# A change to a kernel

A Trainium2 kernel in raw Bass for eight cores. Each change is traced through the code before it is run; then its result is given, and at the end why.

## The inputs

From the reference program:

~~~python
D_MODEL = 1024
BATCH = 16
SEQ = 256
DEPTH = 1
DEC_BATCH = 8
DEC_SEQ = 1024
GRID_W = 64
CHUNK = 64
EPS = 1e-6
N_MOD = 9
D_FF = 2816
GLA_HEADS = 4
GLA_DK = 128
GLA_DV = 256
GLA_LOWRANK = 16
GLA_TAU = 16.0
GLA_QK = GLA_HEADS * GLA_DK
GLA_V = GLA_HEADS * GLA_DV
SSD_HEADS = 16
SSD_HEAD_DIM = 64
SSD_GROUPS = 2
SSD_STATE = 128
SSD_INNER = SSD_HEADS * SSD_HEAD_DIM
SSD_BC = SSD_GROUPS * SSD_STATE
SSD_CONV_DIM = SSD_INNER + 2 * SSD_BC
CONV_K = 3
D_MIX = GLA_V + SSD_INNER
IN_SIZES = (GLA_QK, GLA_QK, GLA_V, GLA_V, GLA_LOWRANK, GLA_LOWRANK,
            SSD_INNER, SSD_CONV_DIM, SSD_HEADS, SSD_HEADS)
N_IN = sum(IN_SIZES)
def setup_inputs(seed: int = 0) -> dict:
    key = jax.random.key(seed)
    ks = jax.random.split(key, 32)
    f32 = jnp.float32
    nrm = lambda k, shape, scale: jax.random.normal(k, shape, f32) * scale
    dt0 = jnp.exp(jax.random.uniform(ks[20], (DEPTH, 2, SSD_HEADS), f32,
                                     math.log(1e-3), math.log(1e-1)))
    return {
        'x_prompt': nrm(ks[0], (BATCH, SEQ, D_MODEL), 1.0),
        'x_sample': nrm(ks[1], (DEC_BATCH, DEC_SEQ, D_MODEL), 1.0),
        'state_gla': nrm(ks[2], (DEC_BATCH, DEPTH, 2, GLA_HEADS, GLA_DK, GLA_DV), 1.0),
        'state_ssd': nrm(ks[3], (DEC_BATCH, DEPTH, 2, SSD_HEADS, SSD_HEAD_DIM, SSD_STATE), 0.1),
        'c': nrm(ks[4], (DEC_BATCH, D_MODEL), 1.0),
        'c_ctx': nrm(ks[5], (D_MODEL,), 1.0),
        'norm_ffn1': 1.0 + nrm(ks[6], (DEPTH, D_MODEL), 0.02),
        'norm_mix': 1.0 + nrm(ks[7], (DEPTH, D_MODEL), 0.02),
        'norm_ffn2': 1.0 + nrm(ks[8], (DEPTH, D_MODEL), 0.02),
        'w_mod': nrm(ks[9], (DEPTH, D_MODEL, N_MOD * D_MODEL), 0.5 * D_MODEL ** -0.5),
        'b_mod': nrm(ks[10], (DEPTH, N_MOD * D_MODEL), 0.02),
        'ffn1_w_in': nrm(ks[11], (DEPTH, D_MODEL, 2 * D_FF), D_MODEL ** -0.5),
        'ffn1_w_out': nrm(ks[12], (DEPTH, D_FF, D_MODEL), D_FF ** -0.5),
        'ffn2_w_in': nrm(ks[13], (DEPTH, D_MODEL, 2 * D_FF), D_MODEL ** -0.5),
        'ffn2_w_out': nrm(ks[14], (DEPTH, D_FF, D_MODEL), D_FF ** -0.5),
        'w_in': nrm(ks[15], (DEPTH, D_MODEL, N_IN), D_MODEL ** -0.5),
        'gla_w_a2': nrm(ks[16], (DEPTH, 2, GLA_LOWRANK, GLA_QK), GLA_LOWRANK ** -0.5),
        'gla_b_a': nrm(ks[17], (DEPTH, 2, GLA_QK), 0.1),
        'gla_norm_w': 1.0 + nrm(ks[18], (DEPTH, GLA_DV), 0.02),
        'conv_w': nrm(ks[19], (DEPTH, CONV_K, CONV_K, SSD_CONV_DIM), 1.0 / CONV_K),
        'conv_b': nrm(ks[21], (DEPTH, SSD_CONV_DIM), 0.02),
        'dt_bias': dt0 + jnp.log(-jnp.expm1(-dt0)),
        'a_log': jnp.log(jax.random.uniform(ks[22], (DEPTH, 2, SSD_HEADS), f32, 1.0, 16.0)),
        'd_skip': 1.0 + nrm(ks[23], (DEPTH, SSD_HEADS), 0.1),
        'ssd_norm_w': 1.0 + nrm(ks[24], (DEPTH, SSD_INNER), 0.02),
        'w_out': nrm(ks[25], (DEPTH, D_MIX, D_MODEL), D_MIX ** -0.5),
        'final_norm': 1.0 + nrm(ks[26], (D_MODEL,), 0.02),
    }
~~~

## The kernel

This version passes the check below. Parts that the changes do not touch are left out, as marked.

~~~python
import contextlib
import numpy as np
import concourse.bass as bass
import concourse.mybir as mybir
from concourse.bass_utils import run_bass_kernel_spmd
F32 = mybir.dt.float32
BF16 = mybir.dt.bfloat16
AF = mybir.ActivationFunctionType
ALU = mybir.AluOpType
D = 1024
TOK = 1536
NCH = 12
# ... lines 13 to 18 left out
class Signals:
# ... lines 20 to 30 left out
    def inc(self, name, *key):
        return self._up(1, name, key)
    def dma(self, name, *key):
        return self._up(16, name, key)
    def at(self, name, *key):
        value = self.table[(name,) + key] if self.table else 1
        return self._sem(name), value
# ... lines 38 to 45 left out
    def take(self, b, kind, *key):
        before = self.last.get(b)
        self.last[b] = (kind,) + key
        self.noted[(kind,) + key] = b
        if before is None:
            return []
        name = self.freed[before[0]]
        sem, value = self.sig.at(name, *before[1:])
        if self.known.get(name, 0) >= value:
            return []
        self.known[name] = value
        return [(sem, value)]
    def ap(self, b):
        return self.ps[:, b * 512:(b + 1) * 512]
    def of(self, kind, *key):
        return self.ap(self.table[(kind,) + key] if self.table else 0)
# ... lines 62 to 64 left out
    def take(self, nelem, dt, align=512):
        self.off = (self.off + align - 1) // align * align
        o = self.base + self.off
        self.off += nelem * _esize(dt)
        assert self.off <= self.size, (self.off, self.size)
        return view(self.sb, o, nelem, dt)
# ... lines 71 to 92 left out
def program(table):
    nc = bass.Bass("TRN2", target_bir_lowering=False)
    def din(name, shape):
        return nc.dram_tensor(name, list(shape), F32, kind="ExternalInput").ap()
    def dout(name, shape):
        return nc.dram_tensor(name, list(shape), F32, kind="ExternalOutput").ap()
# ... lines 99 to 122 left out
    with contextlib.ExitStack() as es:
        sb = es.enter_context(nc.sbuf_tensor("SB", [128, SB_BYTES // 4], F32))
        ps = es.enter_context(nc.psum_tensor("PS", [128, 4096], F32))
        sig = Signals(nc, es, table.get("signals", {}))
        at, inc, dma = sig.at, sig.inc, sig.dma
        banks = Banks(ps, sig, table.get("banks", {}), {
            "rt": "cols", "mod": "modT", "x0": "xT0", "x1": "xT1", "ss": "rs_ln", "g": "sgt", "u": "actT", "o": "xres",
            "row": "bcT", "af": "afT", "dtp": "dt_raw", "q": "qT", "k": "kT", "kt": "kit", "vr": "rs",
            "gate": "gate_e", "d1": "Ek", "cF": "cF", "cB": "comb", "kv": "Sg", "po": "og",
            "ot": "oT", "xc": "pad", "cv": "xc", "xt0": "xtok0", "xt1": "xtok1", "bt": "btok", "cum": "cumS", "cb": "CB",
            "sin": "Sinit", "rec": "Srec", "sout": "stg", "bb": "eL", "yin": "yadd", "byf": "t1", "byb": "t2",
# ... lines 134 to 139 left out
        identF = cst[:, 0:128]
# ... lines 141 to 162 left out
        ARENA = SB_BYTES - arena0
# ... lines 164 to 174 left out
            def take(self, key, until):
                i = self.turn % NSLOT
                self.turn += 1
                before, self.until[i] = self.until[i], until
                self.noted[key] = i
                return i, ([at(*before)] if before else [])
            def of(self, key, k, ncol):
                i = self.past[key] if self.past else 0
                return view(sb, slot_off[i], k * ncol, BF16).rearrange("p (k c) -> p k c", k=k)
# ... lines 184 to 186 left out
        MA = Room(sb, arena0, ARENA)
        MM = Room(sb, o_mm, 20480)
# ... lines 189 to 194 left out
        dsk_bc = bcT[:, 1280:1296]
# ... lines 196 to 204 left out
        class Mix:
            def __init__(self, w, T0, NT, seqs, v, is2d):
# ... lines 207 to 263 left out
                self.padv = MA.take(6 * self.PADN, BF16).rearrange("p (j t) -> p j t", j=6)
                MM.off = 0
                self.Ss = [[MM.take(512, F32) for _ in range(2)] for _ in seqs]
                self.SM = MM.take(2 * 4 * NCK * 8, F32).rearrange("p (d k c h) -> p d k c h", d=2, k=4, c=NCK)
                MM_ph = MM.off
                self.diag = [[MM.take(128, BF16, 256) for _ in range(9)] for _ in range(2)]
                MA.off = MA_scan
# ... lines 271 to 284 stand in the diff
                self.rsd = MM.take(NCK, F32, 256)
                self.T_yn = [MM.take(512, BF16) for _ in range(2)]
                self.units = [(c, d, half) for c in range(NCK) for d in range(2) for half in range(2)]
            def tok(self, tl):
                return slice(self.T0 + tl * 512, self.T0 + (tl + 1) * 512)
            def chunk(self, c):
                return slice(self.T0 + c * 128, self.T0 + (c + 1) * 128)
# ... lines 292 to 307 left out
            def scan_chunk(self, si, d, i):
                cs = self.seqs[si][0]
# ... lines 310 to 314 left out
            def first(self, d, c):
                return any(init == "zero" and c == (cs[0] if d == 0 else cs[-1]) for cs, init, _ in self.seqs)
            def steps(self, i):
# ... lines 318 to 328 stand in the diff
        bc3 = lambda a: a.unsqueeze(2).to_broadcast([128, 8, 64])
        f128 = lambda a: a.rearrange("p (c f) -> p c f", f=128)
        f256 = lambda a: a.rearrange("p (c f) -> p c f", f=256)
        f8 = lambda a: a.rearrange("p (c h) -> p c h", h=8)
# ... lines 333 to 335 left out
        def pe_prog(e):
            def begin(kind, *key, bank=None):
                b = banks.next() if bank is None else bank
                for w in banks.take(b, kind, *key):
                    e.wait_ge(*w)
                return banks.ap(b)
# ... lines 342 to 492 left out
            def ssd(M, g):
# ... lines 494 to 522 left out
                BT, CT = M.xcBC[:, 0, :], M.xcBC[:, 1, :]
                n8 = NCK * 8
                for d in range(2):
                    cl = slice(d * 16 + 8 * g, d * 16 + 8 * g + 8)
                    bk = begin("cum", w, g, d)
                    if g == 0 and d == 0:
                        e.wait_ge(*at("dtal", w))
# ... lines 530 to 532 left out
                for c4 in range(NCK // 4):
                    bk = begin("cb", w, g, c4)
                    for cc in range(4):
                        o = slice((c4 * 4 + cc) * 128, (c4 * 4 + cc + 1) * 128)
                        ins = e.matmul(bk[:, cc * 128:(cc + 1) * 128], BT[:, o], CT[:, o], start=True, stop=True)
                    ins.then_inc(*inc("f_cb", w, g, c4))
                for si, (cs, init, oidx) in enumerate(M.seqs):
                    for d in range(2):
                        if init == "load":
# ... lines 542 to 553 stand in the diff
                    bb = begin("bb", w, g, u, bank=M.units.index(u) % 2)
                    e.matmul(bb.rearrange("p (h t) -> p h t", h=4), identB, negm[d], start=True, stop=False)
                    for h4 in range(4):
                        o_ = bb[:, h4 * 128:(h4 + 1) * 128]
                        e.matmul(o_, M.dtah[:, c, c0 + h4:c0 + h4 + 1].to_broadcast([128, 128]), TRIb[d],
                                 start=False, stop=False)
# ... lines 560 to 608 stand in the diff
                    for g in range(2):
                        bt = begin("yt%d" % g, w, c).bitcast(BF16)
# ... lines 611 to 620 left out
            e.transpose(bk[:, 128:248], rtB[0:120, :], identF[0:120, 0:120]).then_inc(*inc("f_rt"))
# ... lines 622 to 663 left out
        def act_prog(e):
# ... lines 665 to 675 left out
            def norm_mod(i):
                for t in range(3):
# ... lines 678 to 680 left out
                    for k in range(8):
                        e.wait_ge(*at("tm", i, t, k))
                        e.activation(hT[:, k, t * 512:(t + 1) * 512], tmp[(t * 8 + k) % 3], AF.Identity,
                                     bias=modT[:, 3 * i * 8 + k, grp(t):grp(t) + 1],
                                     scale=sclT[:, i, k, grp(t):grp(t) + 1]).then_inc(*inc("hT", i, t, k))
# ... lines 686 to 696 left out
            def gla(M, h):
# ... lines 698 to 729 left out
                for i in range(M.nstep):
                    for si, d, c, on in M.steps(i):
                        if M.first(d, c):
                            continue
                        if i == 0:
                            e.wait_ge(*at("wst", w, h, d))
                            e.wait_ge(*at("sg_ld%d" % d, w, h))
                            scale = M.egref(d, c)
                        else:
                            e.wait_ge(*at("Sg", w, h, si, d, i - 1))
                            scale = M.wst[:, d, c:c + 1]
# ... lines 741 to 757 left out
            def ssd(M, g):
# ... lines 759 to 765 left out
                for j in range(6):
                    ci = M.conv_channel(g, j)
                    for tl in range(NTL):
                        e.wait_ge(*at("f_cv", w, g, j, tl))
                        e.activation(M.xc(j)[:, tl * 512:(tl + 1) * 512], banks.of("cv", w, g, j, tl), AF.Silu,
                                     bias=colsB[:, 108 + ci:109 + ci]).then_inc(*inc("xc", w, g, j, tl))
                for c in range(1, NCK, 2):
                    e.wait_ge(*at("f_xt1", w, g, c))
                    e.copy(M.x_tok[:, c, :], banks.of("xt1", w, g, c).bitcast(BF16)[:, 0:512]) \
                        .then_inc(*inc("xtok1", w, g, c))
                n8 = NCK * 8
                for d in range(2):
                    bk = banks.of("cum", w, g, d)
                    e.wait_ge(*at("ncum", w, g, d))
                    e.activation(M.SM[:, d, 1], f8(bk[:, 0:n8]), AF.Exp)
                    e.activation(M.SM[:, d, 2], f8(bk[:, n8:2 * n8]), AF.Exp).then_inc(*inc("wend", w, g, d))
                    e.activation(M.SM[:, d, 3], f8(bk[:, 2 * n8:3 * n8]), AF.Exp).then_inc(*inc("cumS", w, g, d))
# ... lines 783 to 821 stand in the diff
                e.wait_ge(*at("f_x1", c))
                e.copy(xT[:, 4:8, c * 128:(c + 1) * 128],
# ... lines 824 to 828 left out
            e.activation(a_bc, a_bc, AF.Exp).then_inc(*inc("aexp"))
            for M in MIX:
                w = M.w
                e.wait_ge(*at("dt_raw", w))
# ... lines 833 to 838 stand in the diff
                    ssd(M, g)
                e.wait_ge(*at("sst", w))
                e.activation(M.sst, M.sst, AF.Ln, bias=EPS, scale=1.0 / 1024).then_inc(*inc("sln", w))
                e.wait_ge(*at("sln", w))
                e.activation(M.rsd, M.sst, AF.Exp, scale=-0.5).then_inc(*inc("rsd", w))
# ... lines 844 to 864 left out
        def dve_prog(e):
# ... lines 866 to 912 left out
            def gla(M, h):
                w, NCK, NTL = M.w, M.NCK, M.NTL
                def split(d, c4):
                    cs, lf = slice(c4 * 4, c4 * 4 + 4), M.T_l[(d * (NCK // 4) + c4) % 2]
# ... lines 917 to 928 left out
                for d in range(2):
                    for c4 in range(NCK // 4):
                        n = d * (NCK // 4) + c4
                        Eq, Ek, cs = M.T_Eq[n % 2], M.T_Ek[n % 2], slice(c4 * 4, c4 * 4 + 4)
# ... lines 933 to 948 left out
                for c4 in range(NCK // 4):
                    cs = slice(c4 * 4, c4 * 4 + 4)
# ... lines 951 to 961 left out
                for i in range(M.nstep):
                    for si, d, c, on in M.steps(i):
                        if not on:
                            continue
                        S, kv = M.Sg[si][d], banks.of("kv", w, h, si, d, i)[:, 0:256]
# ... lines 967 to 969 left out
                        else:
                            scale = M.egref(d, c) if i == 0 else M.wst[:, d, c:c + 1]
# ... lines 972 to 987 left out
            def ssd(M, g):
# ... lines 989 to 1007 left out
                for c4 in range(NCK // 4):
                    e.wait_ge(*at("f_bt", w, g, c4))
                    e.tensor_copy(M.B_tok[:, c4 * 4:c4 * 4 + 4, :],
                                  f128(banks.of("bt", w, g, c4).bitcast(BF16)[:, 0:512])).then_inc(*inc("btok", w, g, c4))
                n8 = NCK * 8
# ... lines 1013 to 1020 stand in the diff
                    for d in range(2):
                        if init == "zero":
                            e.memset(M.Ss[si][d], 0.0).then_inc(*inc("Szero", w, g, si, d))
# ... lines 1024 to 1098 stand in the diff
                e.tensor_tensor(M.sst, M.ssacc[:, 0:NCK], M.ssacc[:, NCK:2 * NCK], ALU.add).then_inc(*inc("sst", w))
                e.wait_ge(*at("rsd", w))
                for c in range(NCK):
                    for g in range(2):
                        if c > 0:
                            e.wait_ge(*at("f_yt%d" % g, w, c - 1))
                        e.scalar_tensor_tensor(M.T_yn[g], M.yz[g][:, c, :], M.rsd[:, c:c + 1],
                                               snw_bc[:, g * 512:(g + 1) * 512], ALU.mult, ALU.mult).then_inc(*inc("yn", w, c, g))
# ... lines 1107 to 1131 left out
            for n, (lo, hi) in enumerate(((0, 512), (512, 1024), (1024, 1360))):
                e.wait_ge(*at("f_row", n))
                e.tensor_copy(bcT[:, lo:hi], banks.of("row", n)[:, 0:hi - lo]).then_inc(*inc("bcT", n))
            e.wait_ge(*at("aexp"))
            e.tensor_scalar(a_bc, a_bc, -1.0, None, ALU.mult).then_inc(*inc("a_bc"))
            for d in range(2):
                e.tensor_scalar(negm[d], TRI[d].unsqueeze(1).to_broadcast([128, 4, 128]), -1.0, 30000.0, ALU.add, ALU.mult)
            for M in MIX:
                w, NCK = M.w, M.NCK
                for d in range(2):
                    for tl in range(M.NTL):
                        e.wait_ge(*at("f_af", w, d, tl))
                        e.tensor_copy(M.afT[d][0:16, tl * 512:(tl + 1) * 512], banks.of("af", w, d, tl)[0:16, :]) \
                            .then_inc(*inc("afT", w, d, tl))
                c32 = lambda a: a.unsqueeze(1).to_broadcast([128, NCK, 32])
                e.wait_ge(*at("f_dtp", w))
                e.tensor_tensor(M.dt, banks.of("dtp", w)[:, 0:NCK * 32].rearrange("p (c h) -> p c h", h=32), c32(dtb_bc),
                                ALU.add).then_inc(*inc("dt_raw", w))
                e.wait_ge(*at("dt", w))
                e.tensor_tensor(M.dta, M.dt, c32(a_bc), ALU.mult).then_inc(*inc("dta", w))
                e.wait_ge(*at("dta", w))
# ... lines 1153 to 1158 stand in the diff
                    ssd(M, g)
                ssd_out(M)
            norm_scale(2)
# ... lines 1162 to 1168 left out
        def pool_prog(e):
            def load(key, k, pieces, until):
# ... lines 1171 to 1176 left out
                for p in pieces:
                    n = p.shape[1]
                    e.dma_start(out=sv[:, :, o:o + n], in_=p.rearrange("(k p) c -> p k c", p=128)) \
                        .then_inc(*dma("slot%d" % i, key))
# ... lines 1181 to 1183 left out
            def ffn(i):
# ... lines 1185 to 1188 left out
                    if mod_after_in(i, b):
                        mod(mod_after_in(i, b))
                for m in range(8):
# ... lines 1192 to 1197 stand in the diff
                    load(("wo", M.w, part, blk), nk, [w_out[row0:row0 + nk * 128, blk * ncol:(blk + 1) * ncol]],
                         ("f_o", 1, M.w, part, (blk + 1) * (ncol // 128) - 1, M.NTL - 1))
            def gate_weight(M, h):
# ... lines 1201 to 1208 left out
            for M in MIX:
# ... lines 1210 to 1224 left out
                        wout(M, h, h * 256, 2)
                for g in range(2):
                    load(("X", w, g), 8, [w_in[:, 4128 + g * 512:4128 + (g + 1) * 512]], ("f_xc", w, g, 3, NTL - 1))
# ... lines 1228 to 1234 stand in the diff
            e.dma_start(out=rtA[0:120, :], in_=rt[0:120, :]).then_inc(*dma("consts", 1))
            e.dma_start(out=rtB[0:120, :], in_=rt[120:240, :]).then_inc(*dma("consts", 2))
            for c in range(NCH):
# ... lines 1238 to 1240 left out
                e.dma_start(out=stage[c % 2], in_=xin[c * 128:(c + 1) * 128, :]).then_inc(*dma("x%d" % (c % 2), c))
            e.wait_ge(*at("hT", 1, 2, 7))
            for n, (lo, src) in enumerate(((0, gnw), (256, snw), (1280, dsk), (1296, dtb), (1328, alog))):
                e.dma_start(out=rowtab[0:1, lo:lo + src.shape[1]], in_=src).then_inc(*dma("rows", n))
            for M in MIX:
                w = M.w
                for h in range(4):
                    for si, (cs, init, oidx) in enumerate(M.seqs):
                        for d in range(2):
                            if init == "load":
                                e.wait_ge(*at("comb", w, h, M.NCK // 4 - 1))
                                e.dma_start(out=M.Sg[si][d], in_=sg_in[d, h]).then_inc(*dma("sg_ld%d" % d, w, h))
                    for si, (cs, init, oidx) in enumerate(M.seqs):
                        for d in range(2):
                            if oidx is not None:
                                e.wait_ge(*at("Sfin", w, h, si, d))
                                e.dma_start(out=nsg_out[oidx, d, h], in_=M.Sg[si][d]).then_inc(*dma("nsg", w, h, si, d))
                for g in range(2):
# ... lines 1259 to 1267 stand in the diff
                        for d in range(2):
                            if oidx is not None:
# ... lines 1270 to 1276 stand in the diff
                e.dma_start(out=y_out[c * 128:(c + 1) * 128, :], in_=stage[c % 2]).then_inc(*dma("y%d" % (c % 2), c))
            e.wait_ge(*at("nsg", 0, 3, 1, 1))
            e.wait_ge(*at("nss", 0, 1, 1, 1, 3))
# ... lines 1280 to 1288 left out
def build():
    _, table = program({})
    nc, _ = program(table)
# ... lines 1292 to 1331 left out
def kernel(**inputs):
# ... lines 1333 to 1341 left out
    nss = np.zeros((16, 1, 2, 16, 64, 128), np.float32)
# ... lines 1343 to 1350 left out
~~~

## The check

Each version is built for the chip and then run in the instruction-level simulator with its race detector on. The run must end, and the outputs must be finite and agree with the reference within bounds. A version can fail by a data race, a semaphore race, a deadlock, NaN or inf, wrong values, a read of memory that it has not written, or a refusal by the build. The simulator fills memory that was never written with NaN and refuses most reads of bytes that still belong to an earlier tile. The race detector takes semaphore waits and drains, with what follows from them, as order. Queue order serves between TensorE's matmuls and transposes, except in the row-tile case below; on another engine it does not order a compute instruction's write after an earlier compute instruction's read, whatever the distance. It also counts as data races, when nothing orders them, two engines on one PSUM bank and 32-partition quadrant, reads included; two matmuls from different row tiles of one tiling mode into one bank and quadrant; and two Pool instructions in which different Q7 cores both read or both write the same 16 partitions, the cores being counted from each operand's start partition. A wait on an engine's compute instruction covers its earlier compute instructions. Most reads of SBUF or PSUM bytes last written under another tensor's name are refused, padding included.

## Change 1, to the kernel above

~~~diff
--- before.py
+++ after.py
@@ -271,14 +271,17 @@
                 self.Sstore = [c3(512) for _ in range(2)]
                 self.CB = c3(128, F32)
                 self.T_t1 = [MA.take(512, F32) for _ in range(2)]
-                self.T_t2 = MA.take(512, F32)
-                self.T_zs = MA.take(512, F32)
+                self.T_t2 = [MA.take(512, F32) for _ in range(2)]
                 self.T_junk = MA.take(512, F32)
                 MM.off = MM_ph
-                MM.take(1024, F32)
-                self.T_eL = [MM.take(128, F32) for _ in range(4)]
-                self.T_scr = [MM.take(128, BF16) for _ in range(4)]
-                self.T_xw = [MM.take(512, BF16) for _ in range(2)]
+                self.T_eL = [MM.take(512, F32).rearrange("p (h t) -> p h t", h=4) for _ in range(2)]
+                self.T_scr = [MM.take(512, BF16).rearrange("p (h t) -> p h t", h=4) for _ in range(2)]
+                self.T_xw = [[MM.take(512, BF16) for _ in range(2)] for _ in seqs]
+                spare = MM if is2d else MA
+                self.T_xd = spare.take(512, F32)
+                self.T_zs = [spare.take(512, F32) for _ in range(2)]
+                self.T_stg = [[] if is2d else [MA.take(512, F32) for _ in range(2)] for _ in seqs]
+                self.T_sin = [self.T_junk, self.T_t1[0]]
                 MA.off, MM.off = MA_ssd, 0
                 self.yT = MA.take(8 * NT, BF16).rearrange("p (j t) -> p j t", j=8)
                 self.sst = MM.take(NCK, F32, 256)
@@ -318,11 +321,10 @@
                 for si, (cs, init, oidx) in enumerate(self.seqs):
                     for d in range(2):
                         yield si, d, self.scan_chunk(si, d, i), init == "zero" or i < len(cs) - 1
-            def deferred(self, ui):
-                if ui < max(self.nstep - 1, 7) or ui % 4 != 3:
-                    return []
-                first = 0 if ui - 4 < max(self.nstep - 1, 7) else ui // 4
-                return list(range(first, ui // 4 + 1))
+            def out_slot(self, c):
+                return max(4 * c + 3, self.nstep - 1 + 2 * c)
+            def at_slot(self, ui, after):
+                return [c for c in range(self.NCK) if self.out_slot(c) + after == ui]
         MIX = [Mix(0, 0, 512, [([0, 1], "zero", 0), ([2, 3], "zero", 1)], 0, False),
                Mix(1, 512, 1024, [(list(range(8)), "load", None)], 1, True)]
         v3 = lambda a: a.rearrange("p (h q) -> p h q", h=8)
@@ -542,12 +544,12 @@
                             e.wait_ge(*at("ss_ld%d" % d, w, g))
                             bk = begin("sin", w, g, si, d)
                             for q in range(4):
-                                ins = e.transpose(bk[:, q * 128:(q + 1) * 128], M.T_junk[:, q * 128:(q + 1) * 128], identF)
+                                ins = e.transpose(bk[:, q * 128:(q + 1) * 128], M.T_sin[d][:, q * 128:(q + 1) * 128], identF)
                             ins.then_inc(*inc("f_sin", w, g, si, d))
                 misc = [0]
                 def next_misc():
                     misc[0] += 1
-                    return 2 + (misc[0] - 1) % 2
+                    return (2, 3, 7)[misc[0] % 3]
                 def st_A(u):
                     c, d, half = u
                     c0 = d * 16 + 8 * g + 4 * half
@@ -560,49 +562,57 @@
                         ins = e.matmul(o_, M.dtal[:, c, c0 + h4:c0 + h4 + 1].to_broadcast([128, 128]), TRIb[d],
                                        start=False, stop=(h4 == 3))
                     ins.then_inc(*inc("f_bb", w, g, u))
-                def st_C(c):
-                    gc = slice(c * 128, (c + 1) * 128)
-                    for d, kind in ((0, "byf"), (1, "byb")):
-                        e.wait_ge(*at("Sst", w, g, d, c))
-                        e.matmul(begin(kind, w, g, c, bank=next_misc()), CT[:, gc], M.Sstore[d][:, c, :],
-                                 start=True, stop=True).then_inc(*inc("f_" + kind, w, g, c))
+                def gate_z(c):
                     if c == 0:
                         e.wait_ge(*slots.landed(("Z", w, g)))
                     sZ = slots.of(("Z", w, g), 8, 512)
                     bz = begin("bz", w, g, c, bank=next_misc())
                     acc(bz, [(hT[:, k, M.chunk(c)], sZ[:, k, :]) for k in range(8)]).then_inc(*inc("f_bz", w, g, c))
+                def from_states(c):
+                    gc = slice(c * 128, (c + 1) * 128)
+                    for d, kind in ((1, "byb"), (0, "byf")):
+                        e.wait_ge(*at("Sst", w, g, d, c))
+                        e.matmul(begin(kind, w, g, c, bank=next_misc()), CT[:, gc], M.Sstore[d][:, c, :],
+                                 start=True, stop=True).then_inc(*inc("f_" + kind, w, g, c))
+                def recur(i):
+                    for si, d, c, on in M.steps(i):
+                        if on:
+                            e.wait_ge(*at("xw", w, g, si, d, i))
+                            e.matmul(begin("rec", w, g, si, d, i, bank=next_misc()), M.B_tok[:, c, :], M.T_xw[si][d],
+                                     start=True, stop=True).then_inc(*inc("f_rec", w, g, si, d, i))
+                def states_out():
+                    for si, (cs, init, oidx) in enumerate(M.seqs):
+                        for d in range(2):
+                            if oidx is not None:
+                                e.wait_ge(*at("Srec", w, g, si, d, M.nstep - 1))
+                                bk = begin("sout", w, g, si, d, bank=next_misc())
+                                for q in range(4):
+                                    ins = e.transpose(bk[:, q * 128:(q + 1) * 128], M.Ss[si][d][:, q * 128:(q + 1) * 128],
+                                                      identF)
+                                ins.then_inc(*inc("f_sout", w, g, si, d))
                 st_A(M.units[0])
+                st_A(M.units[1])
                 for ui, u in enumerate(M.units):
                     c, d, half = u
-                    if ui + 1 < len(M.units):
-                        st_A(M.units[ui + 1])
-                    if half == 0:
-                        yin = begin("yin", w, g, c, d, bank=4 + 2 * (c % 2) + d)
+                    if ui < M.nstep:
+                        recur(ui)
+                    if ui + 2 < len(M.units):
+                        st_A(M.units[ui + 2])
+                    for c_ in M.at_slot(ui, 0):
+                        gate_z(c_)
+                    if ui == 5:
+                        states_out()
+                    if ui % 4 == 0:
+                        yin = begin("yin", w, g, c, bank=4 + c % 3)
+                    e.wait_ge(*at("scr", w, g, u))
                     for h4 in range(4):
                         hh = half * 4 + h4
-                        e.wait_ge(*at("scr", w, g, u, h4))
-                        ins = e.matmul(yin[:, hh * 64:(hh + 1) * 64], M.T_scr[h4], M.x_tok[:, c, hh * 64:(hh + 1) * 64],
-                                       start=True, stop=True)
-                        ins.then_inc(*inc("f_scr", w, g, u, h4))
-                    if ui < M.nstep:
-                        for si, d_, c_, on in M.steps(ui):
-                            if on:
-                                e.wait_ge(*at("xw", w, g, si, d_, ui))
-                                e.matmul(begin("rec", w, g, si, d_, ui, bank=next_misc()), M.B_tok[:, c_, :],
-                                         M.T_xw[d_], start=True, stop=True) \
-                                    .then_inc(*inc("f_rec", w, g, si, d_, ui))
-                    if ui == M.nstep - 1:
-                        for si, (cs, init, oidx) in enumerate(M.seqs):
-                            for d_ in range(2):
-                                if oidx is not None:
-                                    e.wait_ge(*at("Srec", w, g, si, d_, M.nstep - 1))
-                                    bk = begin("sout", w, g, si, d_, bank=next_misc())
-                                    for q in range(4):
-                                        ins = e.transpose(bk[:, q * 128:(q + 1) * 128],
-                                                          M.Ss[si][d_][:, q * 128:(q + 1) * 128], identF)
-                                    ins.then_inc(*inc("f_sout", w, g, si, d_))
-                    for c_ in M.deferred(ui):
-                        st_C(c_)
+                        ins = e.matmul(yin[:, hh * 64:(hh + 1) * 64], M.T_scr[ui % 2][:, h4, :],
+                                       M.x_tok[:, c, hh * 64:(hh + 1) * 64],
+                                       start=(d == 0 and hh == 0), stop=(d == 1 and hh == 7))
+                    ins.then_inc(*inc("f_scr", w, g, u))
+                    for c_ in M.at_slot(ui, 0):
+                        from_states(c_)
             def ssd_out(M):
                 w = M.w
                 for c in range(M.NCK):
@@ -783,39 +793,40 @@
                 for c4 in range(NCK // 4):
                     e.wait_ge(*at("f_cb", w, g, c4))
                     e.copy(M.CB[:, c4 * 4:c4 * 4 + 4, :], f128(banks.of("cb", w, g, c4))).then_inc(*inc("CB", w, g, c4))
-                def st_C(c):
-                    e.wait_ge(*at("f_bz", w, g, c))
-                    if c > 0:
-                        e.wait_ge(*at("yz", w, g, c - 1))
-                    e.activation(M.T_zs, banks.of("bz", w, g, c), AF.Tanh, scale=0.5).then_inc(*inc("tz", w, g, c))
-                    e.wait_ge(*at("yz", w, g, c))
-                    o = g * NCK + c
-                    if c == 0 and M.seqs[0][2] is not None:
-                        e.wait_ge(*at("nss", w, g, len(M.seqs) - 1, 1, 3))
-                    e.activation(M.T_junk, M.yz[g][:, c, :], AF.Square, accum_out=M.ssacc[:, o:o + 1]) \
-                        .then_inc(*inc("ssq", w, g, c))
-                for ui, u in enumerate(M.units):
+                def exps(ui, u):
                     c, d, half = u
+                    e.wait_ge(*at("f_bb", w, g, u))
+                    if ui >= 2:
+                        e.wait_ge(*at("scr", w, g, M.units[ui - 2]))
                     for h4 in range(4):
                         hh = half * 4 + h4
-                        if h4 == 0:
-                            e.wait_ge(*at("f_bb", w, g, u))
-                        if ui > 0:
-                            e.wait_ge(*at("scr", w, g, M.units[ui - 1], h4))
-                        ins = e.activation(M.T_eL[h4], banks.of("bb", w, g, u)[:, h4 * 128:(h4 + 1) * 128], AF.Exp,
-                                           bias=M.SM[:, d, 0, c, hh:hh + 1])
-                        ins.then_inc(*(inc("eL", w, g, u) if h4 == 3 else inc("eLh", w, g, u, h4)))
+                        ins = e.activation(M.T_eL[ui % 2][:, h4, :], banks.of("bb", w, g, u)[:, h4 * 128:(h4 + 1) * 128],
+                                           AF.Exp, bias=M.SM[:, d, 0, c, hh:hh + 1])
+                    ins.then_inc(*inc("eL", w, g, u))
+                def store_states(i):
+                    for si, d, c, on in M.steps(i):
+                        if i > 0:
+                            e.wait_ge(*at("Srec", w, g, si, d, i - 1))
+                        elif M.seqs[si][1] == "zero":
+                            e.wait_ge(*at("Szero", w, g, si, d))
+                        else:
+                            e.wait_ge(*at("Sinit", w, g, si, d))
+                        e.copy(M.Sstore[d][:, c, :], M.Ss[si][d]).then_inc(*inc("Sst", w, g, d, c))
+                for ui in range(len(M.units) + 4):
+                    if ui < len(M.units):
+                        exps(ui, M.units[ui])
                     if ui < M.nstep:
-                        for si, d_, c_, on in M.steps(ui):
-                            if ui > 0:
-                                e.wait_ge(*at("Srec", w, g, si, d_, ui - 1))
-                            elif M.seqs[si][1] == "zero":
-                                e.wait_ge(*at("Szero", w, g, si, d_))
-                            else:
-                                e.wait_ge(*at("Sinit", w, g, si, d_))
-                            e.copy(M.Sstore[d_][:, c_, :], M.Ss[si][d_]).then_inc(*inc("Sst", w, g, d_, c_))
-                    for c_ in M.deferred(ui):
-                        st_C(c_)
+                        store_states(ui)
+                    for c in M.at_slot(ui, 1):
+                        e.wait_ge(*at("f_bz", w, g, c))
+                        if c >= 2:
+                            e.wait_ge(*at("yz", w, g, c - 2))
+                        e.activation(M.T_zs[c % 2], banks.of("bz", w, g, c), AF.Tanh, scale=0.5).then_inc(*inc("tz", w, g, c))
+                    for c in M.at_slot(ui, 4):
+                        e.wait_ge(*at("yz", w, g, c))
+                        o = g * NCK + c
+                        e.activation(M.T_junk, M.yz[g][:, c, :], AF.Square, accum_out=M.ssacc[:, o:o + 1]) \
+                            .then_inc(*inc("ssq", w, g, c))
             e.wait_ge(*at("cols"))
             e.activation(scT, cols[:, 72:88], AF.Silu).then_inc(*inc("scT"))
             for c in range(NCH):
@@ -833,6 +844,8 @@
                 e.activation(M.dt, M.dt, AF.Exp).then_inc(*inc("dt_e", w))
                 e.wait_ge(*at("dt_e", w))
                 e.activation(M.dt, M.dt, AF.Ln, bias=1.0).then_inc(*inc("dt", w))
+                e.wait_ge(*at("dtmax", w))
+                e.activation(M.dta, M.dta, AF.Ln).then_inc(*inc("lndt", w))
                 for h in range(4):
                     gla(M, h)
                 for g in range(2):
@@ -1013,8 +1026,9 @@
                 for d in range(2):
                     cl = slice(d * 16 + 8 * g, d * 16 + 8 * g + 8)
                     e.wait_ge(*at("f_cum", w, g, d))
-                    e.tensor_scalar(M.SM[:, d, 0], f8(banks.of("cum", w, g, d)[:, 0:n8]), -1.0, None, ALU.mult) \
-                        .then_inc(*inc("ncum", w, g, d))
+                    e.wait_ge(*at("lndt", w))
+                    e.scalar_tensor_tensor(M.SM[:, d, 0], f8(banks.of("cum", w, g, d)[:, 0:n8]), -1.0, M.dta[:, :, cl],
+                                           ALU.mult, ALU.add).then_inc(*inc("ncum", w, g, d))
                     e.wait_ge(*at("wend", w, g, d))
                     e.tensor_tensor(M.SM[:, d, 2], M.SM[:, d, 2], M.dt[:, :, cl], ALU.mult).then_inc(*inc("wdt", w, g, d))
                 for si, (cs, init, oidx) in enumerate(M.seqs):
@@ -1024,75 +1038,76 @@
                         else:
                             e.wait_ge(*at("f_sin", w, g, si, d))
                             e.tensor_copy(M.Ss[si][d], banks.of("sin", w, g, si, d)).then_inc(*inc("Sinit", w, g, si, d))
-                def st_C(c):
-                    t1, t2 = M.T_t1[c % 2], M.T_t2
+                def weighted_x(i):
+                    for si, d, c, on in M.steps(i):
+                        if on:
+                            if i > 0:
+                                e.wait_ge(*at("f_rec", w, g, si, d, i - 1))
+                            e.tensor_tensor(v3(M.T_xw[si][d]), v3(M.x_tok[:, c, :]), bc3(M.SM[:, d, 2, c, :]), ALU.mult) \
+                                .then_inc(*inc("xw", w, g, si, d, i))
+                def recur(i):
+                    for si, d, c, on in M.steps(i):
+                        if on:
+                            S = M.Ss[si][d]
+                            e.wait_ge(*at("Sdec", w, g, si, d, i))
+                            e.wait_ge(*at("f_rec", w, g, si, d, i))
+                            e.tensor_tensor(S, S, banks.of("rec", w, g, si, d, i), ALU.add) \
+                                .then_inc(*inc("Srec", w, g, si, d, i))
+                def states_out():
+                    for si, (cs, init, oidx) in enumerate(M.seqs):
+                        for d in range(2):
+                            if oidx is not None:
+                                e.wait_ge(*at("f_sout", w, g, si, d))
+                                if g > 0:
+                                    e.wait_ge(*at("nss", w, g - 1, len(M.seqs) - 1, 1, 3))
+                                e.tensor_copy(M.T_stg[si][d], banks.of("sout", w, g, si, d)).then_inc(*inc("stg", w, g, si, d))
+                def combine(c):
+                    t1, t2 = M.T_t1[c % 2], M.T_t2[c % 2]
+                    e.wait_ge(*at("f_byb", w, g, c))
+                    e.tensor_tensor(v3(t2), v3(banks.of("byb", w, g, c)), bc3(M.SM[:, 1, 1, c, :]), ALU.mult) \
+                        .then_inc(*inc("t2", w, g, c))
                     e.wait_ge(*at("f_byf", w, g, c))
                     e.tensor_tensor(v3(t1), v3(banks.of("byf", w, g, c)), bc3(M.SM[:, 0, 1, c, :]), ALU.mult) \
                         .then_inc(*inc("t1", w, g, c))
-                    e.wait_ge(*at("f_byb", w, g, c))
-                    if c > 0:
-                        e.wait_ge(*at("tsum", w, g, c - 1, 4))
-                    e.tensor_tensor(v3(t2), v3(banks.of("byb", w, g, c)), bc3(M.SM[:, 1, 1, c, :]), ALU.mult) \
-                        .then_inc(*inc("t2", w, g, c))
-                    e.wait_ge(*at("t2", w, g, c))
-                    e.tensor_tensor(t1, t1, t2, ALU.add).then_inc(*inc("tsum", w, g, c, 0))
-                    e.wait_ge(*at("tsum", w, g, c, 0))
-                    e.tensor_tensor(v3(t2), v3(M.x_tok[:, c, :]), bc3(dsk_bc[:, 8 * g:8 * g + 8]), ALU.mult) \
-                        .then_inc(*inc("tsum", w, g, c, 1))
-                    e.wait_ge(*at("f_scr", w, g, (c, 1, 1), 3))
-                    e.tensor_tensor(t1, t1, banks.of("yin", w, g, c, 0), ALU.add).then_inc(*inc("yadd", w, g, c, 0))
-                    e.wait_ge(*at("yadd", w, g, c, 0))
-                    e.tensor_tensor(t1, t1, banks.of("yin", w, g, c, 1), ALU.add).then_inc(*inc("yadd", w, g, c, 1))
-                    e.wait_ge(*at("yadd", w, g, c, 1))
-                    e.tensor_tensor(t1, t1, t2, ALU.add).then_inc(*inc("tsum", w, g, c, 4))
+                    e.wait_ge(*at("t1", w, g, c))
+                    e.wait_ge(*at("f_scr", w, g, (c, 1, 1)))
+                    e.tensor_tensor(t1, t1, banks.of("yin", w, g, c), ALU.add).then_inc(*inc("yadd", w, g, c))
+                def gated(c):
+                    t1, t2, zs = M.T_t1[c % 2], M.T_t2[c % 2], M.T_zs[c % 2]
                     e.wait_ge(*at("tz", w, g, c))
-                    e.scalar_tensor_tensor(M.T_zs, M.T_zs, 1.0, banks.of("bz", w, g, c), ALU.add, ALU.mult) \
-                        .then_inc(*inc("zs", w, g, c))
-                    e.wait_ge(*at("zs", w, g, c))
-                    e.scalar_tensor_tensor(M.yz[g][:, c, :], M.T_zs, 0.5, t1, ALU.mult, ALU.mult) \
-                        .then_inc(*inc("yz", w, g, c))
-                for ui, u in enumerate(M.units):
-                    c, d, half = u
-                    c0 = d * 16 + 8 * g
-                    if ui % 16 == 0:
-                        e.wait_ge(*at("CB", w, g, c // 4))
-                    for h4 in range(4):
-                        hh = half * 4 + h4
-                        e.wait_ge(*(at("eL", w, g, u) if h4 == 3 else at("eLh", w, g, u, h4)))
-                        if ui > 0:
-                            e.wait_ge(*at("f_scr", w, g, M.units[ui - 1], h4))
-                        e.scalar_tensor_tensor(M.T_scr[h4], M.T_eL[h4], M.dt[:, c, c0 + hh:c0 + hh + 1], M.CB[:, c, :],
-                                               ALU.mult, ALU.mult).then_inc(*inc("scr", w, g, u, h4))
+                    e.scalar_tensor_tensor(zs, zs, 1.0, banks.of("bz", w, g, c), ALU.add, ALU.mult).then_inc(*inc("zs", w, g, c))
+                    e.wait_ge(*at("yadd", w, g, c))
+                    e.wait_ge(*at("t2xd", w, g, c))
+                    e.tensor_tensor(t1, t1, t2, ALU.add).then_inc(*inc("tsum", w, g, c))
+                    e.wait_ge(*at("tsum", w, g, c))
+                    e.scalar_tensor_tensor(M.yz[g][:, c, :], zs, 0.5, t1, ALU.mult, ALU.mult).then_inc(*inc("yz", w, g, c))
+                e.wait_ge(*at("wdt", w, g, 1))
+                e.wait_ge(*at("cumS", w, g, 1))
+                e.wait_ge(*at("xtok1", w, g, NCK - 1))
+                weighted_x(0)
+                for ui in range(len(M.units) + 4):
+                    if ui < len(M.units):
+                        u = M.units[ui]
+                        c, d, half = u
+                        if ui % 16 == 0:
+                            e.wait_ge(*at("CB", w, g, c // 4))
+                        e.wait_ge(*at("eL", w, g, u))
+                        if ui >= 2:
+                            e.wait_ge(*at("f_scr", w, g, M.units[ui - 2]))
+                        e.tensor_tensor(M.T_scr[ui % 2], M.T_eL[ui % 2], M.CB[:, c, :].unsqueeze(1).to_broadcast([128, 4, 128]),
+                                        ALU.mult).then_inc(*inc("scr", w, g, u))
+                    if ui + 1 < M.nstep and len(M.seqs) == 1:
+                        weighted_x(ui + 1)
                     if ui < M.nstep:
-                        for si, d_, c_, on in M.steps(ui):
-                            if not on:
-                                continue
-                            S = M.Ss[si][d_]
-                            if ui == 0 and si == 0 and d_ == 0:
-                                e.wait_ge(*at("cumS", w, g, 1))
-                                e.wait_ge(*at("xtok1", w, g, NCK - 1))
-                            if ui + si > 0:
-                                e.wait_ge(*at("f_rec", w, g, *((si - 1, d_, ui) if si else (len(M.seqs) - 1, d_, ui - 1))))
-                            e.tensor_tensor(v3(M.T_xw[d_]), v3(M.x_tok[:, c_, :]), bc3(M.SM[:, d_, 2, c_, :]), ALU.mult) \
-                                .then_inc(*inc("xw", w, g, si, d_, ui))
-                            e.wait_ge(*at("Sst", w, g, d_, c_))
-                            e.tensor_tensor(v3(S), v3(S), bc3(M.SM[:, d_, 3, c_, :]), ALU.mult) \
-                                .then_inc(*inc("Sdec", w, g, si, d_, ui))
-                            e.wait_ge(*at("Sdec", w, g, si, d_, ui))
-                            e.wait_ge(*at("f_rec", w, g, si, d_, ui))
-                            e.tensor_tensor(S, S, banks.of("rec", w, g, si, d_, ui), ALU.add) \
-                                .then_inc(*inc("Srec", w, g, si, d_, ui))
-                    if ui == M.nstep - 1:
-                        for si, (cs, init, oidx) in enumerate(M.seqs):
-                            for d_ in range(2):
-                                if oidx is not None:
-                                    e.wait_ge(*at("f_sout", w, g, si, d_))
-                                    if si + d_ > 0:
-                                        e.wait_ge(*at("nss", w, g, *((si, 0) if d_ else (si - 1, 1)), 3))
-                                    e.tensor_copy(f128(M.T_junk), f128(banks.of("sout", w, g, si, d_))) \
-                                        .then_inc(*inc("stg", w, g, si, d_))
-                    for c_ in M.deferred(ui):
-                        st_C(c_)
+                        recur(ui)
+                    if ui + 1 < M.nstep and len(M.seqs) > 1:
+                        weighted_x(ui + 1)
+                    if ui == 6:
+                        states_out()
+                    for c in M.at_slot(ui, 1):
+                        combine(c)
+                    for c in M.at_slot(ui, 2):
+                        gated(c)
             def ssd_out(M):
                 w, NCK = M.w, M.NCK
                 e.wait_ge(*at("ssq", w, 1, NCK - 1))
@@ -1153,6 +1168,8 @@
                 e.tensor_copy(M.dtah, M.dta).then_inc(*inc("dtah", w))
                 e.wait_ge(*at("dtah", w))
                 e.tensor_tensor(M.dtal, M.dta, M.dtah, ALU.subtract).then_inc(*inc("dtal", w))
+                e.wait_ge(*at("dtal", w))
+                e.tensor_scalar(M.dta, M.dt, 1e-19, None, ALU.max).then_inc(*inc("dtmax", w))
                 for h in range(4):
                     gla(M, h)
                 for g in range(2):
@@ -1192,6 +1209,29 @@
                     load(("out", i, m), 22, [wo[:, m * 128:(m + 1) * 128]], ("f_o", i, m, 2))
                     if mod_after_out(i, m):
                         mod(mod_after_out(i, m))
+            def ssd(M, g):
+                w, NCK = M.w, M.NCK
+                e.wait_ge(*at("wdt", w, g, 1))
+                e.wait_ge(*at("cumS", w, g, 1))
+                e.wait_ge(*at("xtok1", w, g, NCK - 1))
+                for ui in range(len(M.units) + 4):
+                    if ui < M.nstep:
+                        for si, d, c, on in M.steps(ui):
+                            if on:
+                                S = M.Ss[si][d]
+                                e.wait_ge(*at("Sst", w, g, d, c))
+                                e.tensor_tensor(v3(S), v3(S), bc3(M.SM[:, d, 3, c, :]), ALU.mult) \
+                                    .then_inc(*inc("Sdec", w, g, si, d, ui))
+                    for c in M.at_slot(ui, 0):
+                        if c > 0:
+                            e.wait_ge(*at("t2xd", w, g, c - 1))
+                        e.tensor_tensor(v3(M.T_xd), v3(M.x_tok[:, c, :]), bc3(dsk_bc[:, 8 * g:8 * g + 8]), ALU.mult) \
+                            .then_inc(*inc("xd", w, g, c))
+                    for c in M.at_slot(ui, 1):
+                        t2 = M.T_t2[c % 2]
+                        e.wait_ge(*at("xd", w, g, c))
+                        e.wait_ge(*at("t2", w, g, c))
+                        e.tensor_tensor(t2, t2, M.T_xd, ALU.add).then_inc(*inc("t2xd", w, g, c))
             def wout(M, part, row0, nk):
                 ncol = 512 if nk > 2 else 1024
                 for blk in range(1024 // ncol):
@@ -1228,7 +1268,9 @@
                     load(("BC", w, g), 8, [w_in[:, 5152 + g * 128:5152 + (g + 1) * 128],
                                            w_in[:, 5408 + g * 128:5408 + (g + 1) * 128]], ("f_xc", w, g, 5, NTL - 1))
                     load(("Z", w, g), 8, [w_in[:, 3104 + g * 512:3104 + (g + 1) * 512]], ("f_bz", w, g, NCK - 1))
+                ssd(M, 0)
                 wout(M, 4, 1024, 8)
+                ssd(M, 1)
             ffn(2)
         def sp_prog(e):
             e.dma_start(out=cst, in_=consts_d).then_inc(*dma("consts", 0))
@@ -1259,9 +1301,9 @@
                     for si, (cs, init, oidx) in enumerate(M.seqs):
                         for d in range(2):
                             if init == "load":
-                                e.wait_ge(*(at("f_cb", w, g, M.NCK // 4 - 1) if d == 0 else at("f_sin", w, g, si, 0)))
+                                e.wait_ge(*at("f_cb", w, g, M.NCK // 4 - 1))
                                 for q in range(4):
-                                    e.dma_start(out=M.T_junk[:, q * 128:(q + 1) * 128],
+                                    e.dma_start(out=M.T_sin[d][:, q * 128:(q + 1) * 128],
                                                 in_=ss_in[d, 8 * g + 2 * q:8 * g + 2 * q + 2].rearrange("h p n -> (h p) n")) \
                                         .then_inc(*dma("ss_ld%d" % d, w, g))
                     for si, (cs, init, oidx) in enumerate(M.seqs):
@@ -1270,7 +1312,7 @@
                                 e.wait_ge(*at("stg", w, g, si, d))
                                 for q in range(4):
                                     e.dma_start(out=nss_out[oidx, d, 8 * g + 2 * q:8 * g + 2 * q + 2].rearrange("h p n -> (h p) n"),
-                                                in_=M.T_junk[:, q * 128:(q + 1) * 128]).then_inc(*dma("nss", w, g, si, d, q))
+                                                in_=M.T_stg[si][d][:, q * 128:(q + 1) * 128]).then_inc(*dma("nss", w, g, si, d, q))
             for c in range(NCH):
                 e.wait_ge(*at("yst0", c))
                 e.wait_ge(*at("yst1", c))
~~~

### Trace

1. The hunks, in diff order.
 - Mix buffers: `T_t2` doubles, `T_eL`/`T_scr` become half-wide pairs, `T_xw` is per sequence, `T_xd`/`T_zs` go to MM (w=1) or MA (w=0), `T_stg` is new in MA, and `T_sin` aliases `T_junk` and `T_t1[0]`.
 - `out_slot`/`at_slot` replace `deferred`.
 - PE: misc banks 2, 3, 7; one `yin` bank 4+c%3 accumulated over both directions; `recur`, `states_out`, `gate_z`, `from_states`.
 - ACT: `exps`, `store_states`, tanh at slot+1, Square at slot+4, and `lndt`; its old `nss` wait is gone.
 - DVE: `ncum` adds ln dt; `scr` is one op; `combine`/`gated`; `stg` goes to `T_stg`; `dtmax`.
 - Pool: new `ssd`, doing `Sdec`, `xd`, `t2xd`.
 - SP: `ss_ld` into `T_sin`, `nss` out of `T_stg`.

2. Does MM fit? For w=1: `Ss` 4096, `SM` 2*4*8*8*4 = 2048, so `MM_ph` = 6144. Then eL 4096 → 10240, scr 2048 → 12288, xw 2048 → 14336, xd 2048 → 16384, zs 4096 → 20480. The limit is 20480 and the assert is `<=`, so it fits exactly. For w=0: 8192+1024+4096+2048+4096 = 19456. In MA, w=1 takes five 2048 buffers, as before; w=0 adds seven, on half the tokens.

3. Are the slots free of cycles for w=1? `out_slot` gives 7, 9, 11, 15, 19, 23, 27, 31. At PE slot 9, `gate_z(1)` needs the bank of bz(0). DVE reads that last in `gated(0)`, iteration 9, after scr(9). scr(9) needs eL(9), whose `f_bb` was issued at PE slot 7, and f_scr(7), also slot 7. `tz(0)` is in ACT iteration 8. No cycle. `from_states(0)` at slot 7 needs Sst at i=7, which needs Srec(6) and so PE slot 6. The last Square is at 31+4 = 35, inside range(36).

4. And w=0? Slots are 3, 7, 11, 15. `recur(0)` opens four banks out of three; the fourth waits for the first Srec. DVE gives it in iteration 0 after scr(0), and weighted_x(1) comes after `recur(0)` when there are two sequences. `states_out` at PE slot 5 opens four: the first reuses bz(0), finished by DVE iteration 5, and the fourth needs the first `stg`, in DVE iteration 6. scr(6) needs `f_bb` from slot 4. It moves on.

5. Does the single `yin` group keep its sums? Only d=0, hh=0 has `start`, which clears the bank's bits. hh 1–7 overwrite where bits are clear, and d=1 adds. The Trainium skill's PSUM page states exactly this use of the first flag. Bank 4 is taken for c=3 at slot 12 after yadd(0) in iteration 8.

6. Is `T_t1`/`T_t2`/`T_zs` reuse ordered? combine(c) rewrites t1 that yz(c-2) read. gated(c-1) lies between them and waits for `tsum(c-1)`, issued after yz(c-2), so that wait covers it. yz reads zs without a zs wait, but tsum was issued after zs and is waited for. Pool's t2xd waits for `t2`, and tsum waits for `t2xd`. tanh(c) waits for yz(c-2). All ordered.

7. `T_eL`: ACT waits scr(ui-2). `T_scr`: DVE waits f_scr(ui-2). `T_xw`: waits f_rec(i-1). At the turn of g, ACT has waited for the last yz, and DVE for the last f_scr and Sdec. `T_sin[1]` = `T_t1[0]` is loaded after `f_cb` of g; PE reached that through xc of g, which ACT issued after the last Square and yz of the earlier g. Closed.

8. `dta` is rewritten by `dtmax` only after `dtal`, and ACT's Ln waits for `dtmax`. The floor 1e-19 keeps Ln finite. `ncum` has one PSUM tensor, which is legal. Pool operands are all SBUF.

9. Pool queues Z of g=1 before `ssd(M, 0)`. Could that load wait for f_bz of g=0? With three slots yes, with four no: Z1 would then replace BC0. `NSLOT` is left out, so nothing is concluded.

10. Who protects `T_stg` while SP reads it? The old ACT line was `if c == 0 and M.seqs[0][2] is not None: e.wait_ge(*at("nss", w, g, len(M.seqs) - 1, 1, 3))`, in each g. It held ACT, and through `yz`/`ssq` everything later, behind the output DMAs. It is removed.
 The new line is `if g > 0: e.wait_ge(*at("nss", w, g - 1, ...))`. Trips: w=0 g=0, none; w=0 g=1, waits for g=0's sixteen DMAs; w=1, `oidx` is None, so no wait at all. Thus the DMAs of w=0 g=1 that read `T_stg[si][d]` are waited for only by SP's closing `at("nss", 0, 1, 1, 1, 3)`.

11. Are those bytes written again? `T_stg` of w=0 lies in the scan part of MA. MA is one Room over the arena, and the phases reset its offset (`MA.off = MA_scan`, `MA.off, MM.off = MA_ssd, 0`). Mix 1 with 1024 tokens takes from the same Room; its starting offset is in left-out lines, but overlaying the two mixes is what such a Room is for. Its gla buffers are written by PE-fed DVE and ACT work with no printed wait on `nss`. Completion of the `stg` copy orders only the DMA's start, and the Trainium skill says that only the full completion count shows a DMA done. So a write from w=1 meets an unordered DMA read. The w=0 `yT`, also reset to `MA_ssd`, may reach it too. Within g=1's own pass, the wait for g=0 does close.

12. Weighing: banks, slots, space and the accumulation close. What remains is the output DMA from `T_stg` in w=0 g=1, left unprotected when ACT's wait was dropped. The overlay depends on an unseen offset, as does the slot count. The forecast is a data race between that DMA's read and a later writer of the arena.

Verdict before the run: it fails with a data race (chance of passing: 36 in 100).

### Result

The version failed with a data race.

~~~text
RaceCondition: Single-core race (core 0)
WRITE(SB) without proper synchronization with prior op READ(SB) that updates s_nss to 272, but this WRITE only waited on s_nss >= 256. The prior op is SDMA packets on HWDGE queue of SP (qSPDynamicHW) engines 0,1,2,3,4,5,6,7,8,9,10,11,12,13,14,15 (#52 on engine 0).
Prior Instruction I-16765 :  SP DMACopy out=[dt.float32@nss_set+65536:[[128, 128], [1, 128]]] in=[dt.float32@SB_set+47360:[[52736, 128], [1, 128]]] queue=qSPDynamicHW mode=Copy oob_is_err=True cce_op=AluOpType.bypass single_packet=False ant_dge_precooked=True  update:S[s_nss]+=16
Current Instruction I-14357 : DVE TensorTensor out=[dt.bfloat16@SB_set+94720:[[105472, 128], [1, 512]]] in=[dt.float32@PS_set+3072:[[4096, 128], [1, 512]], dt.bfloat16@SB_set+40192:[[105472, 128], [0, 4], [1, 128]]] op=AluOpType.mult  update:S[s_cF]++1
~~~

## Trying a fix

Steps 10 and 11 found it. 272/16 is the seventeenth `nss` DMA: w=0, g=1, first piece. Bfloat16 offset 94720 equals float32 offset 47360, so Mix 1's `cF` write hits `T_stg`. DVE waited only for g=0's 256; it needs g=1's 512 before leaving `ssd`.

~~~diff
--- before.py
+++ after.py
@@ -1111,4 +1111,6 @@
             def ssd_out(M):
                 w, NCK = M.w, M.NCK
+                if M.seqs[0][2] is not None:
+                    e.wait_ge(*at("nss", w, 1, len(M.seqs) - 1, 1, 3))
                 e.wait_ge(*at("ssq", w, 1, NCK - 1))
                 e.tensor_tensor(M.sst, M.ssacc[:, 0:NCK], M.ssacc[:, NCK:2 * NCK], ALU.add).then_inc(*inc("sst", w))
~~~

DVE waits for all 32 DMAs, count 512, before `sst`; ACT waits for `sst`, so both engines reach the next mix ordered. SP needs only `stg` copies issued earlier, so no cycle forms, and no count follows 512. Mix 1 skips the wait. The main risk is a hidden fault in Mix 1's eight-chunk scan, which the stopped run had not yet shown; the slots, banks and aliases close on paper. Chance of passing: 84 in 100.

The patched version failed with a data race.

~~~text
RaceCondition: Single-core race (core 0)
WRITE(SB) without proper synchronization with prior op WRITE(SB) which is Activation instruction #873, but this WRITE is only synchronized with Activation instructions through #872.
Prior Instruction I-12039 : ACT Activation out=[dt.float32@SB_set+52096:[[52736, 128], [1, 512]], dt.float32@SB_set+41216:[[52736, 128], [1, 1]]] in=[dt.bfloat16@SB_set+74240:[[105472, 128], [1, 512]], 0, 1, 0] func=ActivationFunctionType.Square  update:S[s_ssq]++1
Current Instruction I-12056 : ACT Activation out=[dt.float32@SB_set+52096:[[52736, 128], [1, 512]], dt.float32@SB_set+41217:[[52736, 128], [1, 1]]] in=[dt.bfloat16@SB_set+74752:[[105472, 128], [1, 512]], 0, 1, 0] func=ActivationFunctionType.Square  update:S[s_ssq]++1
~~~

### A second try, on top of the first

The first fault is gone; one it hid now shows. Both Squares write `T_junk`; their accumulators, 41216 and 41217, are adjacent columns. Offset 52096 lies above Mix 0's `T_stg` at 47360, so this is Mix 1, c=0 and c=1. `out_slot` gives 7 and 9, so `at_slot(ui, 4)` puts the Squares in ACT iterations 11 and 13. Square(1) waits for yz(1), which DVE's iteration 11 supplies from eL(11), issued before Square(0); exps(13) also needs scr(11) and `f_bb`(13), and neither covers Square(0). Nothing proves Square(0) complete. Squares 1 and 2, in iterations 13 and 15, have the same gap. At spacing four, yz(c) needs an eL issued after Square(c-1). The two-slot spacing of the new `out_slot` and the Square's delay set it off. Each Square has to wait for its predecessor's `ssq`.

~~~diff
--- before.py
+++ after.py
@@ -825,4 +825,6 @@
                     for c in M.at_slot(ui, 4):
                         e.wait_ge(*at("yz", w, g, c))
+                        if c > 0:
+                            e.wait_ge(*at("ssq", w, g, c - 1))
                         o = g * NCK + c
                         e.activation(M.T_junk, M.yz[g][:, c, :], AF.Square, accum_out=M.ssacc[:, o:o + 1]) \
~~~

Each wait names an earlier ACT instruction, so it cannot deadlock, and every Square of one g now follows the last on `T_junk`. Between the two values of g, the convolution chain orders them, as in Mix 0. At spacing two, `combine(2)` in iteration 12 still follows `gated(1)` in 11, so `T_t1` and `T_t2` hold. The rest of Mix 1 and the values remain unproven. Chance of passing: 82 in 100.

The patched version passed the check.

The run confirms both waits together; the `ssq` hunk had no run alone, and nothing was run on a chip. The patch cures the write over the DMA's source. Waiting in `ssd_out` gives up overlap of Mix 0's output step with those DMAs. A wait at Mix 1's start would also serve, provided that `yT` does not reach `T_stg`, which left-out lines decide. "before leaving `ssd`" misplaces the wait, which opens `ssd_out`. "aliases close on paper" was false: `T_junk` did not. "At spacing four, yz(c) needs an eL issued after Square(c-1)" is false for the last chunk, whose yz comes after the last eL; there `tz(c)` gives the order, since tanh(c) is issued after Square(c-1). The writer's Mix rested on left-out lines.

## Why change 1 failed

The rule is the message's: a write has to be ordered after an earlier DMA's read of the same bytes. The Trainium skill's DMA page agrees that only the full completion count shows a DMA done. Before the change, ACT's wait on `nss` of the same g reached DVE through `ssq`; the new wait names only g-1. Nothing orders the pair on a chip, so `nss` could be stored wrong; not run.

The second fault follows from the check's rule that, outside TensorE, queue order does not order a compute instruction's write after an earlier compute instruction's read; the second message shows that it treats two writes on ACT the same way. No printed line reads what a Square leaves in `T_junk`, so on the printed code that wait protects no output value and only satisfies the check.

The trace in hindsight. The forecast was right. Step 10 decided it: the dropped ACT wait per g, and the new wait that covers only g-1. Step 11 named the later Mix 1 writer; it rested on Mix 1's left-out starting offset, and the matching address supports it. Step 12 was wrong that only the output DMA remained: no step had checked the Squares' writes to `T_junk` against each other, and the run of the first try reported that pair. Step 9 rested on the left-out `NSLOT` and concluded nothing; the patched version ran to its end, so that deadlock doubt is settled. The first message speaks against step 11's doubt about `yT` over `T_stg`: in the failing version Mix 0's `yT` writes run ahead of the `s_cF` write that it names, with no wait on g=1's `nss` before them, and were not reported; in the patched version the wait stands ahead of `ssd_out`'s DVE work.

To carry over. When a change moves a DMA's source into a new buffer and replaces the wait on its last transfer by one on the previous round, check who waits for the final round before the memory is reused by the next phase. When it also respaces a schedule, check again each scratch buffer that one engine rewrites, at the closest spacing.
